# A change to a kernel

A Trainium2 kernel in raw Bass. Each change is traced through the code before it is run; then its result is given, and at the end why.

## The inputs

From the reference program:

~~~python
D_MODEL = 1024
BATCH = 1
SEQ = 512
DEPTH = 1
D_MIX = D_MODEL
EPS = 1e-6
ROPE_THETA = 10000.0
MLA_HEADS = 8
MLA_QK_NOPE = 64
MLA_QK_ROPE = 32
MLA_QK_DIM = MLA_QK_NOPE + MLA_QK_ROPE
MLA_V_DIM = 64
MLA_Q_RANK = 256
MLA_KV_RANK = 128
MLA_WIDTH = MLA_HEADS * MLA_V_DIM
ATTN_BLOCK = 128
RET_HEADS = 8
RET_HEAD_DIM = 64
RET_WIDTH = RET_HEADS * RET_HEAD_DIM
RET_CHUNK = 128
IN_SPLITS = (
    MLA_Q_RANK,
    MLA_KV_RANK,
    MLA_QK_ROPE,
    RET_WIDTH, RET_WIDTH, RET_WIDTH, RET_WIDTH,
)
IN_COLS = sum(IN_SPLITS)
PEER_HEADS = 8
PEER_N_KEYS = 128
PEER_N_EXPERTS = PEER_N_KEYS * PEER_N_KEYS
PEER_KEY_DIM = 256
PEER_HALF = PEER_KEY_DIM // 2
PEER_TOPK = 16
PEER_TOKEN_BLOCK = 128
DEPTH_2 = 2
N_MIXERS = 4
NORM_EPS = 1e-6
HEAD_DIM = 64
NEG_INF = -1e30
POOL_WINDOWS = (2, 4, 8, 16)
POOL_GROUP = D_MODEL // len(POOL_WINDOWS)
DIFF_HEADS = D_MODEL // (2 * HEAD_DIM)
DIFF_SUBLN_EPS = 1e-5
Q_BLOCK = 128
LRU_WIDTH = D_MODEL
LRU_BLOCKS = D_MODEL // HEAD_DIM
def setup_inputs(seed=0):
    out = dict(first_inputs(seed))
    for name, value in second_inputs(seed + 1).items():
        if name != "x":
            out[name + "_2"] = value
    return out
def setup_inputs(seed=0):
    import zlib
    import numpy as np
    out = dict(_drawn_inputs(seed))
    spreads = {}
    factors = {'g_q_norm': 8.0,
     'g_kv_norm': 3.652,
     'g_ret_norm': 11.146,
     'diff_lam_q1_2': 3.364,
     'ffn_conv_b_2': 4.471,
     'g_norm2': 4.142,
     'diff_lam_k2_2': 2.808}
    for name, (base, spread) in spreads.items():
        noise = np.random.default_rng([zlib.crc32(name.encode()), seed]).standard_normal(out[name].shape)
        drawn = base * np.exp(spread * noise) if base else spread * noise
        out[name] = jnp.asarray(drawn.astype(out[name].dtype))
    for name, factor in factors.items():
        out[name] = (out[name] * factor).astype(out[name].dtype)
    return out
~~~

## The kernel

This version passes the check below. Parts that the changes do not touch are left out, as marked.

~~~python
from contextlib import ExitStack
import numpy as np
import concourse.bass as bass
from concourse import mybir
F32 = mybir.dt.float32
F32R = mybir.dt.float32r
I32 = mybir.dt.int32
U32 = mybir.dt.uint32
ACT = mybir.ActivationFunctionType
ALU = mybir.AluOpType
AX = mybir.AxisListType.X
P = 128
# ... lines 13 to 17 left out
MLA_QK = NOPE + ROPE
RET_H, RET_D = 8, 64
PEER_H, PEER_KEYS, TOPK = 8, 128, 16
N_EXP = PEER_KEYS * PEER_KEYS
DIFF_H, HD = 8, 64
SUBLN_EPS = 1e-5
# ... lines 24 to 28 left out
PI_HI = float(np.float32(6.28125))
PI_MID = float(np.float32(TWO_PI - PI_HI))
PI_MID = float((np.float32(PI_MID).view(np.uint32) & np.uint32(0xFFFFF000)).view(np.float32))
PI_LO = float(np.float32(TWO_PI - PI_HI - PI_MID))
NEG = -1e30
FAR_BELOW = -3.0e38
PAIRS = 16 + 7 * 8 + 8
CHUNK, STAGES, SLOTS = 2048, 2, 4
C_LAT, C_KV, C_RQK, C_RG, C_RV = 0, 1, 2, 6, 8
C_UQ, C_UKV, C_OUT, C_QUERY, C_PEER = 10, 11, 12, 16, 24
PEER_STEPS = N_EXP // 256
C_V = C_PEER + PEER_STEPS
C_POOL = C_V + PEER_STEPS
C_FFN1 = C_POOL + 1
C_QKV = C_FFN1 + 2 * FT
C_WO = C_QKV + 12
C_FFN2 = C_WO + 4
C_END = C_FFN2 + 2 * FT
VEC = {}
for _name, _n in (("c", 8), ("b_ada", 48), ("g_norm1", 8), ("g_q", 2), ("g_kv", 1), ("g_ret", 4), ("g_norm2", 8),
                  ("g_final", 8), ("mix0", 8), ("mix1", 8), ("pool_scale", 8), ("subln", 1), ("ffn0", 8),
                  ("ffn1", 8), ("final", 8), ("conv0", 4 * FT), ("conv1", 4 * FT),
                  ("inv64", 1), ("inv96", 1), ("sign64", 1), ("sign96", 1)):
    VEC[_name] = (sum(n for _, n in VEC.values()), _n)
NVEC = sum(n for _, n in VEC.values())
ONES, IDENT, SWAP64, SWAP96, BLOCKMEAN, CAUSAL, IOTA = range(7)
NTAB = 7
TB = 32
SP = 128
TD = T - SP
SLOT_GROUPS = P // SP
ROUNDS = PEER_H * TOPK // SLOT_GROUPS
# ... lines 61 to 67 stand in the diff
GATE_AT = (5, 9, 13, 17)
INDEX_AT = (8, 12, 16, 18)
EXP_AT = (1, 5, 9, 13)
class Chain:
    def __init__(self, eng, sem):
        self.eng, self.sem, self.n = eng, sem, 0
    def __call__(self, ins):
        ins.then_inc(self.sem, 1)
        self.n = self.n + 1
        self.eng.wait_ge(self.sem, self.n)
def build(nc, A, O):
    out = O.get("out")
    with ExitStack() as ctx:
        def sb(name, shape, dt=F32, scope=ctx):
            return scope.enter_context(nc.sbuf_tensor("sb_" + name, shape, dt))
        def sem(name):
            return ctx.enter_context(nc.semaphore(name))
        def sems(stage, *names):
            return {n: sem(stage + "_" + n) for n in names}
        xT = sb("xT", [P, KT, T])
        hH = sb("hH", [P, KT, T], F32R)
        hL = sb("hL", [P, KT, T], F32R)
        stage = [sb(f"stage{i}", [P, CHUNK]) for i in range(STAGES)]
        wH = [sb(f"wH{i}", [P, CHUNK], F32R) for i in range(SLOTS)]
        wL = [sb(f"wL{i}", [P, CHUNK], F32R) for i in range(SLOTS)]
        vec = sb("vec", [P, NVEC])
        tab = sb("tab", [P, NTAB, P])
        mod = sb("mod", [P, 48])
        gain1 = sb("gain1", [P, KT])
        gain2 = sb("gain2", [P, KT])
        small = sb("small", [P, 16])
# ... lines 99 to 109 left out
        with ExitStack() as s1:
            ada = [sb(f"ada{i}", [P, CHUNK], scope=s1) for i in range(4)]
            ada_sum1 = sb("ada_sum1", [P, CHUNK], scope=s1)
# ... lines 113 to 130 left out
        with ExitStack() as s4:
            fromsel = sb("fromsel", [P, 3, TD], scope=s4)
# ... lines 133 to 135 left out
            row_at = sb("row_at", [P, ROUNDS], U32, scope=s4)
            row_gate = sb("row_gate", [P, ROUNDS], scope=s4)
            row_act = sb("row_act", [P, ROUNDS], scope=s4)
# ... lines 139 to 163 left out
        oneJ, oneI = [[scr[:, 4 * q + i, :].rearrange("p (t n) -> p t n", t=4) for i in range(4)] for q in range(2)]
        wa = [scr[:, m, 0:TD] for m in range(2)]
        gin = [scr[:, 2 + 2 * i:4 + 2 * i, 0:TD] for i in range(2)]
        both = tab[:, IDENT, :] if SLOT_GROUPS == 1 else sinkv[:, 0:SP]
# ... lines 168 to 193 left out
        s_ada = sems("ada", "silu", "exp", "summed", "cols", "mod")
        s_norm = sems("norm", "sq", "sum", "rec", "root", "xr", "t", "hi", "lo")
        NORMS = (("norm1", KT, 1), ("normq", 2, 1), ("normkv", 1, 1), ("norm2", KT, 1), ("final1", KT, 0),
                 ("mix0", KT, 0), ("ffn0", KT, 1), ("mix1", KT, 1), ("ffn1", KT, 1), ("final2", KT, 0))
        NORM_GAIN = {"normq": "g_q", "normkv": "g_kv", "final1": "g_final", "mix0": "mix0", "ffn0": "ffn0",
                     "mix1": "mix1", "ffn1": "ffn1", "final2": "final"}
        FOLDED = ("ffn0", "mix1", "ffn1")
        def norm_out(k):
            return scr[:, (7, 8, 0, 1)[k % 4], :]
        def norm_bank(name):
            return 3 if name in ("mix1", "ffn1") else 0 if name in ("final1", "final2") else 7
        def n_at(name, what):
            at = 0
            for n, tiles, split in NORMS:
                if n == name:
                    return at
                if what in ("rec", "root"):
                    at += 1
                elif what == "xr":
                    at += 0 if n in NORM_GAIN else tiles
                elif what == "t":
                    at += 0 if n in FOLDED or n == "mix0" else tiles
                else:
                    at += tiles * split if what in ("hi", "lo") else tiles
        s_tab = sems("ropetab", "arg", "sin", "signed")
        s_turn = sems("turn", "proj", "copied", "perm", "roped")
        s_rp = sems("rproj", "proj", "gate", "value")
        s_rt = sems("ret", "scores", "decayed", "y", "ycopied", "ld0", "ld1", "ld2", "ld3")
        s_rn = sems("retn", "mean", "cent", "sq", "var", "rec", "root", "scaled", "spread", "gexp", "gated", "yn", "hi", "lo")
        s_mr = sems("mrope", "proj", "copied", "perm", "roped", "kr")
        s_mk = sems("mkv", "k", "kcopied", "v", "vcopied")
        s_ma = sems("mla", "scores", "negmax", "exp", "probs", "trans", "pt", "o", "hi", "lo")
# ... lines 226 to 232 stand in the diff
            return 16 * (r // 4 + 1) + 4 * per * i
        s_e = sems("peer", "wg0", "wg1", "ga0", "ga1", "wa", "hi", "lo", "o", "added")
        s_p = sems("pool", "rooted", "gained", "final", "win", "hi", "lo", "proj", "added")
        s_f = sems("ffn", "proj", "conv", "gelu", "act", "hi", "lo", "o", "added")
        def f_at(l, what):
            return l * FT * {"proj": 2, "o": KT, "added": KT}.get(what, 1)
        s_dv = sems("dvals", "v", "copied", "root")
        s_da = sems("diff", "lam", "scores", "negmax", "exp", "probs", "trans", "at", "o")
        s_dn = sems("subln", "sq", "sum", "rec", "root", "eps", "scaled", "spread", "yn", "hi", "lo")
        v_chain = sem("v_chain")
        p_chain = sem("p_chain")
        stored = sem("stored")
        def load(sp, c, src, c0=None):
            k = c if c0 is None else c0
            n = src.shape[-1]
            if k >= STAGES:
                sp.wait_ge(w_split, c - (STAGES - 1))
            sp.dma_start(stage[k % STAGES][:, 0:n], src).then_inc(ld_stage[k % STAGES], 16)
        def landed(k, i=0, per=0):
            return 16 * (k // STAGES + 1) + i * (16 * per // STAGES)
        def split_hi(act, k, n=CHUNK, i=0, per=0):
            act.wait_ge(ld_stage[k % STAGES], landed(k, i, per))
            if k >= SLOTS:
                act.wait_ge(w_begun, k - SLOTS + 2 + i * per)
            act.activation(wH[k % SLOTS][:, 0:n], stage[k % STAGES][:, 0:n], ACT.Copy).then_inc(w_hi, 1)
        def split_lo(dve, k, n=CHUNK, i=0, per=0):
            dve.wait_ge(w_hi, k + 1 + i * per)
            dve.tensor_tensor(wL[k % SLOTS][:, 0:n], stage[k % STAGES][:, 0:n], wH[k % SLOTS][:, 0:n],
                              ALU.subtract).then_inc(w_split, 1)
        def chunk_len(k):
            if k == C_KV:
# ... lines 264 to 268 left out
            if k > C_FFN1 and k < C_QKV:
                return CHUNK if is_up(k - C_FFN1) else D
            if k > C_FFN2 and k < C_END:
                return CHUNK if is_up(k - C_FFN2) else D
            return CHUNK
        def is_up(r):
            return r == 0 or (r % 2 == 1 and r != 2 * FT - 1)
        def split_hi_at(act, k):
            if k < C_END:
                split_hi(act, k, chunk_len(k))
# ... lines 279 to 315 left out
        def _(sp):
# ... lines 317 to 320 left out
            sp.dma_start(tab[:, :, :], A["tables"]).then_inc(ld_const, 16)
# ... lines 322 to 350 left out
            for s in range(2):
                load(sp, C_PEER + s, A["u_l"][s])
            with sp.Fori(0, (PEER_STEPS - 4) // 4) as i:
                for q in range(4):
                    load(sp, C_PEER + 2 + q + 4 * i, A["u_l"][4 * i + q + 2], C_PEER + 2 + q)
            for s in range(PEER_STEPS - 2, PEER_STEPS):
                load(sp, C_PEER + s, A["u_l"][s])
            wd_i = wd.rearrange("b j i t -> j b i t")
            for par in range(2):
                sp.wait_ge(s_w[f"st{par}"], 16 * (NTB // 2))
            for par in range(2):
                sp.dma_start(wg[par][:, :, :, :], wd_i[:, :, 4 * par:4 * par + 4, :]).then_inc(s_e[f"wg{par}"], 16)
            def gate_load(s0, i=0):
                par = s0 % 2
                if s0 < 2:
                    sp.wait_ge(s_u[f"st{par}"], 16)
                else:
                    sp.wait_ge(s_e["wa"], 2 * (s0 - 1) + 8 * i)
                sp.dma_start(gin[par], gd[s0 + 4 * i]).then_inc(s_e[f"ga{par}"], 16)
            def spread_load(s0, i=0):
                par = (s0 // 2) % 2
                sp.wait_ge(s_e["wa"], 2 * (s0 - 2) + 8 * i)
                sp.dma_start(wg[par][:, :, :, :], wd_i[:, :, bass.ds(2 * s0 + 8 * i, 4), :]
                             ).then_inc(s_e[f"wg{par}"], 16)
# ... lines 375 to 379 left out
            for par in range(2):
                sp.wait_ge(s_u[f"st{par}"], 16 * (PEER_STEPS // 2))
# ... lines 382 to 411 left out
        def _(act):
            def norm(name, src, nkt, gains=None, shifts=None, dstH=None, dstL=None, ready=None, mod_at=None,
                     late=None, pairs=False, squared=None, beside=()):
                s = s_norm
                for k in range(nkt):
# ... lines 417 to 421 left out
                    if name in FOLDED and not late:
                        act.activation(dstH[:, k, :], src(k), ACT.Identity,
                                       scale=col(NORM_GAIN[name], k)).then_inc(s["hi"], 1)
                if late:
                    act.wait_ge(*late)
                    for k in range(nkt):
                        act.activation(dstH[:, k, :], src(k), ACT.Identity,
                                       scale=col(NORM_GAIN[name], k)).then_inc(s["hi"], 1)
# ... lines 430 to 439 left out
                if name in NORM_GAIN:
                    for k in range(nkt if dstH is not None else 0):
                        act.wait_ge(s["t"], n_at(name, "t") + k + 1)
                        act.activation(dstH[:, k, :], norm_out(k), ACT.Copy).then_inc(s["hi"], 1)
                    return
                for k in range(nkt):
# ... lines 446 to 449 left out
                    act.activation(d, scr[:, k % 2, :], ACT.Identity, scale=gains(k),
                                   bias=shifts(k)).then_inc(s["t"], 1)
                    act.wait_ge(s["t"], n_at(name, "t") + k + 1)
                    act.activation(dstH[:, k, :], d, ACT.Copy).then_inc(s["hi"], 1)
# ... lines 454 to 458 left out
            act.activation(sc1[:, :], col("c", 0, 8), ACT.Exp, scale=-1.0).then_inc(s_ada["exp"], 1)
# ... lines 460 to 470 left out
            for t in range(4):
# ... lines 472 to 475 left out
                act.activation(lat[0:n, t, :], ps[0:n, t % 2, :], ACT.Copy).then_inc(s_turn["copied"], 1)
            for t in range(8):
# ... lines 478 to 480 left out
                act.activation(qk[:, t, :], ps[:, t % 2, :], ACT.Copy).then_inc(s_turn["copied"], 1)
# ... lines 482 to 484 left out
            act.wait_ge(s_turn["copied"], 4)
            norm("normq", lambda k: lat[:, k, :], 2)
            for t in range(4):
# ... lines 488 to 490 left out
                act.activation(rg[:, t, :], ps[:, t % 2, :], ACT.Copy).then_inc(s_rp["gate"], 1)
# ... lines 492 to 498 left out
            for m in range(4):
# ... lines 500 to 503 left out
                act.activation(qk[:, m, :], ps[:, 4 + m % 2, :], ACT.Copy).then_inc(s_rt["ycopied"], 1)
                if m == 0:
                    act.wait_ge(s_rn["gated"], 1)
# ... lines 507 to 513 left out
            for m in range(4):
                act.wait_ge(s_rn["yn"], m + 1)
                act.activation(hH[:, 4 + m, :], qk[:, m, :], ACT.Copy).then_inc(s_rn["hi"], 1)
            act.wait_ge(s_rn["lo"], 4)
            for k in range(2):
                act.activation(qnH[:, k, :], lat[:, k, :], ACT.Copy).then_inc(s_norm["hi"], 1)
            act.activation(kvH[:, 0, :], lat[:, 2, :], ACT.Copy).then_inc(s_norm["hi"], 1)
            for h in range(MLA_H):
                act.wait_ge(s_mr["proj"], h + 1)
                act.activation(qh[0:MLA_QK, h, :], ps[0:MLA_QK, h % 2, :], ACT.Copy).then_inc(s_mr["copied"], 1)
            split_hi_at(act, C_OUT)
            for h in range(MLA_H):
                act.wait_ge(s_mk["k"], h + 1)
                act.activation(kh[0:NOPE, h, :], ps[0:NOPE, h % 2, :], ACT.Copy).then_inc(s_mk["kcopied"], 1)
            split_hi_at(act, C_OUT + 1)
            def mla_pt(u):
# ... lines 530 to 533 left out
                act.activation(scr[:, 2:2 + qt + 1, qt * P:(qt + 1) * P],
                               ps[:, 2 + u % 2, 0:(qt + 1) * P].rearrange("p (k n) -> p k n", n=P),
                               ACT.Copy).then_inc(s_ma["pt"], 1)
                if qt == 0 and h >= 1 and h % 2 == 0:
                    mla_hi(h // 2 - 1)
            def mla_hi(m):
                act.wait_ge(s_ma["o"], 2 * m + 2)
                act.activation(hH[:, m, :], ps[:, 4 + m % 2, :], ACT.Copy).then_inc(s_ma["hi"], 1)
            for u in range(MLA_H * TT):
# ... lines 543 to 546 left out
                act.activation(scr[:, u % 2, 0:n], ps[:, u % 2, 0:n], ACT.Exp, bias=stats[:, 1, u:u + 1],
                               scale=MLA_QK ** -0.5, accum_out=stats[:, 2, u:u + 1]).then_inc(s_ma["exp"], 1)
# ... lines 549 to 557 left out
                 ready=(s_wo["added"], 0), mod_at=4)
            def keys_copy(t):
                act.wait_ge(s_q["scores"], t + 1)
                if t >= 2:
                    act.wait_ge(s_q["top"], t - 1)
                act.activation(sc_k[t % 2][:, :, :], ps[:, 2 + t % 2, :].rearrange("p (a n) -> p a n", n=P),
                               ACT.Copy).then_inc(s_q["scopied"], 1)
            for t in range(16):
                if t % 2 == 0:
                    split_hi_at(act, C_QUERY + t // 2 + 2)
                act.wait_ge(s_q["proj"], t + 1)
                if t >= 2:
                    act.wait_ge(s_q["scores"], t - 1)
                act.activation(qp[t % 2][:, :], ps[:, t % 2, :], ACT.Copy).then_inc(s_q["copied"], 1)
                if t >= 1:
                    keys_copy(t - 1)
            keys_copy(15)
            act.wait_ge(s_g["tok"], 1)
            act.activation(tok[:, :], ps[:, 6:8, :].rearrange("p b n -> p (b n)"), ACT.Copy).then_inc(s_g["copied"], 1)
            def gate_exp(tt):
                act.wait_ge(s_q["negbest"], tt + 1)
                act.activation(best[:, :, :], best[:, :, :], ACT.Exp).then_inc(s_q["gexp"], 1)
            def selection_copy(n, r):
                act.wait_ge(s_q["trans"], n - 2)
                act.activation(fromsel[:, r, (n // 3 - 1) * P:n // 3 * P], ps[:, 4 + r, 0:P],
                               ACT.Copy).then_inc(s_q["tcopied"], 1)
            def unit_gelu(s0, m, i=0):
                act.wait_ge(s_u["a"], 2 * s0 + m + 1 + 8 * i)
                if m == 0 and s0 >= 2:
                    act.wait_ge(s_u[f"st{s0 % 2}"], 16 * (s0 // 2) + 32 * i)
                act.activation(ga[s0 % 2][:, m, :], ps[:, 2 * (s0 % 2) + m, 0:TD], ACT.Gelu).then_inc(s_u["gelu"], 1)
# ... lines 589 to 594 stand in the diff
                    act.wait_ge(s_w[f"st{par}"], 16 * i)
                act.wait_ge(s_w["prod"], g0 + 1 + 16 * i)
                act.activation(wst[par][:, :, 4 * (g0 % (TB // 4)):4 * (g0 % (TB // 4)) + 4],
                               ps[:, 4 + g0 % 4, :].rearrange("p (t i) -> p i t", t=4),
                               ACT.Copy).then_inc(s_w["copied"], 1)
                if g0 % (TB // 4) == TB // 4 - 1:
                    act.wait_ge(s_w["copied"], g0 + 1 + 16 * i)
                    act.dma_start(wd[g0 // (TB // 4) + 2 * i], wst[par][:, :, :]).then_inc(s_w[f"st{par}"], 16)
            for s in range(W_FIRST):
                split_hi(act, C_PEER + s + 2)
                for tt in range(1, TT):
                    if GATE_AT[tt] == s:
                        selection_copy(3 * tt, 2)
                    if INDEX_AT[tt] == s:
                        selection_copy(3 * tt + 1, 0)
                        selection_copy(3 * tt + 2, 1)
                for m in range(2):
                    unit_gelu(s, m)
                unit_store(s)
                for tt in range(TT):
                    if EXP_AT[tt] == s:
# ... lines 616 to 623 stand in the diff
                    unit_store(W_FIRST + q, i)
            with act.Fori(0, (PEER_STEPS - W_END) // 4 - 1) as i:
                for q in range(4):
                    split_hi(act, C_PEER + W_END + 2 + q, CHUNK, i, 4)
                    for m in range(2):
                        unit_gelu(W_END + q, m, i)
                    unit_store(W_END + q, i)
            def peer_act(s0, i=0, has_split=True):
                if has_split and s0 >= 2:
                    split_hi(act, C_V + s0 + 2, CHUNK, i, 4)
                for m in range(2):
                    act.wait_ge(s_e["wa"], 2 * s0 + m + 1 + 8 * i)
                    if s0 >= 2:
                        act.wait_ge(s_e["o"], s0 - 1 + 4 * i)
                    act.activation(waH[s0 % 2][m][:, :], wa[m], ACT.Copy).then_inc(s_e["hi"], 1)
            for s in range(PEER_STEPS - 4, PEER_STEPS):
                split_hi(act, C_PEER + s + 2)
                for m in range(2):
                    unit_gelu(s, m)
                unit_store(s)
                if s >= PEER_STEPS - 2:
                    peer_act(s - PEER_STEPS + 2)
            split_hi(act, C_V + 2)
            split_hi(act, C_V + 3)
            act.wait_ge(s_g["used"], ROUNDS)
            act.activation(row_act[:, :], row_act[:, :], ACT.Gelu).then_inc(s_g["gelu"], 1)
            with act.Fori(0, PEER_STEPS // 4 - 1) as i:
                for q in range(4):
                    peer_act(2 + q, i)
            for s in range(PEER_STEPS - 2, PEER_STEPS):
                peer_act(s, has_split=s + 2 < PEER_STEPS)
            for k in range(3):
                split_hi_at(act, C_POOL + k)
            for k in range(KT):
# ... lines 658 to 661 left out
                act.activation(scr[:, 2 * (k % 2) + 1, :], xT[:, D_ORDER[k], :], ACT.Square,
                               scale=col("g_final", D_ORDER[k])).then_inc(s_norm["sq"], 1)
# ... lines 664 to 667 left out
            for k in range(KT):
                act.wait_ge(s_norm["t"], n_at("final1", "t") + k + 1)
                act.activation(xT[:, k, :], xT[:, k, :], ACT.Identity, scale=col("g_final", k)).then_inc(s_p["gained"], 1)
            for g in range(len(WINDOWS)):
                act.wait_ge(s_p["win"], g + 1)
                act.activation(hH[:, 2 * g:2 * g + 2, :], window(g), ACT.Copy).then_inc(s_p["hi"], 1)
            def ffn_act(l, c, s0, i=0, has_a=True, splits=2):
                s = s_f
                for q in range(splits):
                    k = c + 2 * s0 + 1 + q
                    split_hi(act, k, CHUNK if is_up(k - c) else D, i, 4)
# ... lines 679 to 687 left out
                act.activation(faH[s0 % 2][:, :], fa[s0 % 2][:, :], ACT.Copy).then_inc(s["hi"], 1)
            def ffn_scalar(l, c):
                ffn_act(l, c, 0, splits=0)
                split_hi(act, c + 2, D)
# ... lines 692 to 706 left out
            for t in range(16):
# ... lines 708 to 710 left out
                act.activation(dqk[:, t, :], ps[:, t % 2, :], ACT.Copy).then_inc(s_turn["copied"], 1)
# ... lines 712 to 715 left out
            def diff_at(u):
# ... lines 717 to 720 left out
                act.activation(scr[:, 5:9, qt * P:(qt + 1) * P],
                               ps[:, 4 + u % 2, :].rearrange("p (k n) -> p k n", n=P),
                               ACT.Copy).then_inc(s_da["at"], 1)
                if qt == 0 and h >= 1:
                    diff_y(h - 1)
            def diff_y(h):
                act.wait_ge(s_da["o"], h + 1)
                act.activation(dqk[:, h, :], ps[:, 6 + h % 2, :], ACT.Copy)
                act.activation(dqk[:, 8 + h, :], ps[:, 6 + h % 2, :], ACT.Square).then_inc(s_dn["sq"], 1)
            for u in range(DIFF_H * TT):
# ... lines 731 to 733 left out
                for c in range(2):
                    act.activation(scr[:, 2 * (u % 2) + c, :], ps[:, 2 * (u % 2) + c, :], ACT.Exp,
                                   bias=dstat[:, 1, u, c:c + 1], scale=HD ** -0.5,
# ... lines 737 to 743 left out
            act.activation(scr[0:DIFF_H, 5, :], ps[0:DIFF_H, 1, :], ACT.Square,
                           scale=SUBLN_EPS ** 0.5).then_inc(s_dn["eps"], 1)
            act.wait_ge(s_dn["rec"], 1)
            act.activation(scr[0:DIFF_H, 1, :], scr[0:DIFF_H, 0, :], ACT.Sqrt).then_inc(s_dn["root"], 1)
            for h in range(DIFF_H):
                act.wait_ge(s_dn["yn"], h + 1)
                act.activation(hH[:, h, :], dqk[:, h, :], ACT.Copy).then_inc(s_dn["hi"], 1)
# ... lines 751 to 758 left out
        def _(dve):
# ... lines 760 to 845 left out
            def gain(g, scale, name):
                chain(dve.tensor_scalar(g[:, :], scale, 1.0, None, ALU.add))
# ... lines 848 to 869 left out
            chain(dve.tensor_copy(sinkv[:, 22:24], tab[:, BLOCKMEAN, 0:P:RET_D]))
# ... lines 871 to 890 left out
            for w in range(RET_H // 2 * TT):
# ... lines 892 to 902 left out
                if w in (4, 8):
                    b = w // 4 - 1
                    dve.wait_ge(s_rn["gexp"], b + 1)
                    dve.tensor_tensor(rg[:, 2 * b:2 * b + 2, :], rg[:, 2 * b:2 * b + 2, :], gate,
                                      ALU.mult).then_inc(s_rn["gated"], 1)
# ... lines 908 to 915 left out
            chain(dve.tensor_copy(decay[0][0:RET_H, :].rearrange("p (h n) -> p h n", n=RET_D),
                                  tab[0:RET_H, IDENT, 0:RET_H].unsqueeze(2).broadcast_to([RET_H, RET_H, RET_D])))
# ... lines 918 to 921 left out
            var, recip, root, scale = (scr[0:RET_H, q, :] for q in (1, 2, 3, 4))
# ... lines 923 to 926 left out
            chain(dve.tensor_tensor(scale, var, root, ALU.mult))
            chain(dve.scalar_tensor_tensor(scale, scale, -0.5, root, ALU.mult, ALU.mult))
            dve.scalar_tensor_tensor(scale, scale, 1.5, root, ALU.add, ALU.mult).then_inc(s_rn["scaled"], 1)
# ... lines 930 to 959 left out
            for u in range(MLA_H * TT):
# ... lines 961 to 964 left out
                chain(dve.tensor_tensor(diag, diag, tab[:, CAUSAL, :], ALU.add))
# ... lines 966 to 1001 left out
            def column(t, r, i, per):
                return t[:, r:r + 1] if isinstance(i, int) else t[:, bass.ds(r + per * i, 1)]
# ... lines 1004 to 1007 left out
            def row_sum(r, i=0, per=0):
                dve.wait_ge(s_g[f"ld{r % 4}"], row_landed(ROUNDS + r, i, per))
                dve.wait_ge(s_g["used"], ROUNDS + r + per * i)
                dve.scalar_tensor_tensor(tok[:, :], rows[r % 4][:, :], column(row_act, r, i, per), tok[:, :],
                                         ALU.mult, ALU.add).then_inc(s_g["used"], 1)
            def early_dots(tt, j):
                n = 4 * (tt - 2) + j
                for r in range(ROUNDS_A * n // 8, ROUNDS_A * (n + 1) // 8) if tt >= 2 else ():
                    row_dot(r)
            def row_places():
                for g in range(SLOT_GROUPS):
                    at, own = slice(g * SP, (g + 1) * SP), slice(g * ROUNDS, (g + 1) * ROUNDS)
                    chain(dve.tensor_copy(row_gate[at, :], chosen[0:SP, 2, own]))
                    op = dve.scalar_tensor_tensor(row_at[at, :], chosen[0:SP, 0, own], float(PEER_KEYS),
# ... lines 1022 to 1024 left out
                op.then_inc(s_g["at"], 1)
                dve.wait_ge(s_g["at"], 1)
# ... lines 1027 to 1031 left out
            for tt in range(TT):
# ... lines 1033 to 1038 left out
                split_lo(dve, C_PEER + 2 + 4 * tt)
# ... lines 1040 to 1049 left out
                dve.tensor_scalar(second[:, :, :], posf[:, 0], 1.0, 8.0, ALU.is_equal, ALU.mult)
                chain(dve.scalar_tensor_tensor(last[:, :, :], posf[:, 0], 9.0, posf[:, 1], ALU.is_equal, ALU.mult))
# ... lines 1052 to 1060 left out
                split_lo(dve, C_PEER + 3 + 4 * tt)
                early_dots(tt, 1)
                iota = tab[:, IOTA, 0:TOPK].unsqueeze(1).broadcast_to([P, PEER_H * TOPK, TOPK])
                for half in range(2):
                    dve.tensor_tensor(picks[half], iota, posf[:, half].rearrange("p h k -> p (h k)").unsqueeze(2)
                                      .broadcast_to([P, PEER_H * TOPK, TOPK]), ALU.is_equal).then_inc(v_chain, 1)
                chain.n += 2
                split_lo(dve, C_PEER + 4 + 4 * tt)
                early_dots(tt, 2)
                dve.wait_ge(v_chain, chain.n)
                f = topf[:, tt, :, :].rearrange("p (h two) a -> p h two a", two=2)
                for half in range(2):
                    e4 = picks[half].rearrange("p (h k) a -> p h k a", h=PEER_H)
                    op = dve.tensor_tensor(e4, e4, f[:, :, half, :].unsqueeze(2)
                                           .broadcast_to([P, PEER_H, TOPK, TOPK]), ALU.mult)
                chain(op)
                dve.wait_ge(s_q["gexp"], tt + 1)
                chain(dve.tensor_reduce(gsum[:, 0, :], best[:, :, :], AX, ALU.add))
                chain(dve.reciprocal(gsum[:, 1, :], gsum[:, 0, :]))
                if tt >= 2:
                    dve.wait_ge(s_q["trans"], 3 * (tt - 1) - 2)
                dve.tensor_tensor(chosen[:, 2, :].rearrange("p (h k) -> p h k", k=TOPK), best[:, :, :],
                                  gsum[:, 1, :].unsqueeze(2).broadcast_to([P, PEER_H, TOPK]),
                                  ALU.mult).then_inc(s_q["chosen"], 1)
                split_lo(dve, C_PEER + 5 + 4 * tt)
                early_dots(tt, 3)
                dve.wait_ge(s_q["chosen"], 3 * tt + 1)
            key_indices(TT - 1)
            for k in range(4 * TT + 2, W_FIRST + 2):
                split_lo(dve, C_PEER + k)
            dve.wait_ge(s_q["tcopied"], 3 * (TT - 1))
            iota4 = tab[:, IOTA, :].unsqueeze(1).broadcast_to([P, 4, P])
            def hits(g0, i=0, first=False):
                par = g0 % 4
                if not first:
# ... lines 1096 to 1107 stand in the diff
                    if g == 1:
                        split_lo(dve, C_PEER + W_FIRST + 2 + q)
                for r in range(ROUNDS_B // 4):
                    row_dot(ROUNDS_A + ROUNDS_B // 4 * q + r)
            with dve.Fori(1, (W_END - W_FIRST) // 4) as i:
                for q in range(4):
                    for g in range(4):
                        hits(4 * q + g, i)
                        if g == 1:
                            split_lo(dve, C_PEER + W_FIRST + 2 + q, CHUNK, i, 4)
                    for r in range(ROUNDS_W // 4):
                        row_dot(ROUNDS_A + ROUNDS_B + ROUNDS_W // 4 * (q - 4) + r, i, ROUNDS_W)
            with dve.Fori(0, (PEER_STEPS - W_END) // 4 - 1) as i:
                for q in range(4):
                    split_lo(dve, C_PEER + W_END + 2 + q, CHUNK, i, 4)
                    for r in range(ROUNDS_C * q // 4, ROUNDS_C * (q + 1) // 4):
                        row_dot(FIRST_C + r, i, ROUNDS_C)
            def peer_dve(s0, i=0, has_split=True):
                if has_split and s0 >= 2:
                    split_lo(dve, C_V + s0 + 2, CHUNK, i, 4)
                par = (s0 // 2) % 2
                dve.wait_ge(s_e[f"wg{par}"], 16 * (s0 // 4 + 1) + 16 * i)
                dve.wait_ge(s_e[f"ga{s0 % 2}"], 16 * (s0 // 2 + 1) + 32 * i)
                for m in range(2):
                    if s0 >= 1:
                        dve.wait_ge(s_e["lo"], 2 * s0 + m - 1 + 8 * i)
                    dve.tensor_tensor(wa[m].rearrange("p (b t) -> p b t", b=NTB),
                                      gin[s0 % 2][:, m, :].rearrange("p (b t) -> p b t", b=NTB),
                                      wg[par][:, :, 2 * (s0 % 2) + m, :], ALU.mult).then_inc(s_e["wa"], 1)
                for m in range(2):
                    dve.wait_ge(s_e["hi"], 2 * s0 + m + 1 + 8 * i)
                    dve.tensor_tensor(waL[s0 % 2][m][:, :], wa[m], waH[s0 % 2][m][:, :],
                                      ALU.subtract).then_inc(s_e["lo"], 1)
            dve.wait_ge(s_w["prod"], TD // 4)
            for q in range(4):
# ... lines 1143 to 1145 left out
                for r in range(ROUNDS_L * q // 4, ROUNDS_L * (q + 1) // 4):
                    row_dot(ROUNDS - ROUNDS_L + r)
# ... lines 1148 to 1152 left out
            if SLOT_GROUPS == 2:
                chain(dve.tensor_tensor(both, tab[:, IDENT, 0:SP], tab[:, IDENT, SP:P], ALU.add))
# ... lines 1155 to 1158 left out
            with dve.Fori(0, PEER_STEPS // 4 - 2) as i:
                for q in range(4):
                    peer_dve(6 + q, i)
                    for r in range(ROUNDS_V // 4):
                        row_sum(6 + ROUNDS_V // 4 * q + r, i, ROUNDS_V)
            for s in range(PEER_STEPS - 2, PEER_STEPS):
                peer_dve(s, has_split=s + 2 < PEER_STEPS)
                for r in range(5):
                    row_sum(ROUNDS - 5 * (PEER_STEPS - s) + r)
# ... lines 1168 to 1235 left out
            def ffn_dve(l, c, s0, i=0, has_a=True, splits=2, has_o=True):
# ... lines 1237 to 1242 left out
                for q in range(2):
                    k = c + 2 * s0 + 1 + q
                    if q < splits:
                        split_lo(dve, k, CHUNK if is_up(k - c) else D, i, 4)
# ... lines 1247 to 1249 left out
                if has_a:
                    b0 = VEC[f"conv{l}"][0]
                    def cv(j):
                        if isinstance(i, int):
                            return vec[:, b0 + 4 * s0 + j:b0 + 4 * s0 + j + 1]
                        return vec[:, bass.ds(b0 + 4 * s0 + j + 8 * i, 1)]
# ... lines 1256 to 1299 left out
            for j in range(16):
# ... lines 1301 to 1307 left out
                dve.tensor_scalar(dv[:, tt, c * 256:(c + 1) * 256], ps[:, 4 + j % 2, 0:256], small[:, 8 + tt:9 + tt],
                                  None, ALU.mult).then_inc(s_dv["copied"], 1)
            for q in range(2):
                op = dve.tensor_tensor_reduce(out=sinkv[:, 0:HD], in0=lams[:, 2 * q, :], in1=lams[:, 2 * q + 1, :],
                                              scale=1.0, scalar=0.0, op0=ALU.mult, op1=ALU.add,
# ... lines 1313 to 1322 left out
            chain(dve.tensor_copy(rope_d[0:DIFF_H, :, :].rearrange("p a (b n) -> p (a b) n", n=P),
                                  tab[0:DIFF_H, IDENT, 0:DIFF_H].unsqueeze(2).broadcast_to([DIFF_H, DIFF_H, P])))
# ... lines 1325 to 1340 left out
            var, recip, root, scale = (scr[0:DIFF_H, q, :] for q in (2, 0, 1, 4))
# ... lines 1342 to 1346 left out
            chain(dve.tensor_tensor(scale, var, root, ALU.mult))
            chain(dve.scalar_tensor_tensor(scale, scale, -0.5 * (1.0 - LAM_INIT), root, ALU.mult, ALU.mult))
            dve.scalar_tensor_tensor(scale, scale, 1.5 * (1.0 - LAM_INIT), root, ALU.add,
# ... lines 1350 to 1366 left out
        def _(pool):
# ... lines 1368 to 1377 left out
            pool.wait_ge(s_g["at"], 1)
            for r in range(2 * ROUNDS):
                if r >= 4:
                    pool.wait_ge(s_g["used"], r - 3)
                pool.indirect_dma_start(rows[r % 4][:, :], None, A["u_rows" if r < ROUNDS else "v_rows"],
                                        bass.IndirectOffsetOnAxis(ap=row_at[:, r % ROUNDS:r % ROUNDS + 1], axis=0)
# ... lines 1384 to 1410 left out
        def _(pe):
            def norm(name, nkt):
                s = s_norm
                for k in range(nkt):
                    pe.wait_ge(s["sq"], n_at(name, "sq") + k + 1)
                    pe.matmul(ps[:, norm_bank(name), :], tab[:, ONES, :], scr[:, k % 2, :], start=k == 0,
# ... lines 1417 to 1423 left out
            def mod_cols(bank, first, weights, n):
                for f in range(n):
                    m = pe.matmul(ps[:, bank, first + f:first + f + 1], weights[:, f * P:(f + 1) * P],
                                  tab[:, ONES, 0:1], start=True, stop=True)
# ... lines 1428 to 1433 left out
            for t in range(4):
                if t % 2 == 0:
                    chunk(C_LAT + t // 2)
                if t >= 2:
                    pe.wait_ge(s_turn["copied"], t - 1)
# ... lines 1439 to 1444 left out
            for t in range(9):
                if t < 8:
                    if t % 2 == 0:
                        chunk(C_RQK + t // 2)
                    if t >= 2:
                        pe.wait_ge(s_turn["copied"], 4 + t - 1)
                    else:
                        pe.wait_ge(s_turn["copied"], t + 3)
                    tile(C_RQK + t // 2, t % 2, ps[:, t % 2, :], s_turn["proj"])
                if t >= 1:
                    pe.wait_ge(s_turn["copied"], 4 + t)
                    if t >= 3:
                        pe.wait_ge(s_turn["roped"], t - 2)
                    pe.matmul(ps[:, 2 + (t - 1) % 2, :], tab[:, SWAP64, :], qk[:, t - 1, :], start=True,
# ... lines 1459 to 1510 left out
            for m in range(4):
                pe.wait_ge(s_rt["ycopied"], m + 1)
                pe.matmul(ps[:, (0, 1, 6, 7)[m], :], tab[:, BLOCKMEAN, :], qk[:, m, :], start=True,
# ... lines 1514 to 1522 left out
            pe.wait_ge(s_turn["copied"], 4)
            pe.wait_ge(s_rn["rec"], 1)
            pe.matmul(ps[0:MLA_QK, 2, :], tab[0:MLA_QK, SWAP96, 0:MLA_QK], lat[0:MLA_QK, 3, :], start=True,
# ... lines 1526 to 1528 left out
            for h in range(MLA_H + 1):
                if h < MLA_H:
                    if h >= 2:
                        pe.wait_ge(s_mr["copied"], h - 1)
                    product(pe, C_UQ, ps[0:MLA_QK, h % 2, :], slice(h * MLA_QK, (h + 1) * MLA_QK), 2,
                            MLA_H * MLA_QK, qnH, qnL, s_mr["proj"], h == 0)
                if h >= 1:
                    pe.wait_ge(s_mr["copied"], h)
# ... lines 1537 to 1540 left out
                    pe.matmul(ps[0:MLA_QK, 2 + h % 2, :], tab[0:MLA_QK, SWAP96, 0:MLA_QK], qh[0:MLA_QK, h - 1, :],
# ... lines 1542 to 1560 left out
            def mla_rest(u):
# ... lines 1562 to 1565 left out
                for k in range(qt + 1):
                    m = pe.transpose(ps[:, 2 + u % 2, k * P:(k + 1) * P], scr[:, u % 2, k * P:(k + 1) * P],
                                     tab[:, IDENT, :])
# ... lines 1569 to 1598 left out
                    pe.wait_ge(s_wo["added"], t - 3)
                tile(C_OUT + t // 2, t % 2, ps[:, t % 4, :], s_wo["proj"])
            norm("norm2", KT)
            pe.wait_ge(s_q["keys"], 16)
            def key_scores(t):
                pe.wait_ge(s_q["copied"], t + 1)
                if t >= 2:
                    pe.wait_ge(s_q["scopied"], t - 1)
                for tt in range(TT):
                    m = pe.matmul(ps[:, 2 + t % 2, tt * P:(tt + 1) * P], qp[t % 2][:, tt * P:(tt + 1) * P],
                                  keysT[:, t % 2, :], start=True, stop=True)
                m.then_inc(s_q["scores"], 1)
            for t in range(16):
                if t % 2 == 0:
                    chunk(C_QUERY + t // 2)
                if t >= 2:
                    pe.wait_ge(s_q["copied"], t - 1)
                tile(C_QUERY + t // 2, t % 2, ps[:, t % 2, :], s_q["proj"], halves_of("norm2") if t == 0 else None)
                if t >= 1:
                    key_scores(t - 1)
            key_scores(15)
            for k in range(KT):
                for g in range(SLOT_GROUPS):
                    dst = ps[g * SP:(g + 1) * SP, 6 + k // 4, k % 4 * P:(k % 4 + 1) * P]
                    pe.matmul(dst, hH[:, k, 0:SP].bitcast(F32), tab[:, IDENT, :], start=True, stop=False)
                    m = pe.matmul(dst, hL[:, k, 0:SP].bitcast(F32), tab[:, IDENT, :], start=False, stop=True)
            m.then_inc(s_g["tok"], 1)
            pe.wait_ge(s_g["copied"], 1)
            def selection(n, r):
                pe.wait_ge(s_q["chosen"], n + 1)
                if n >= 6:
# ... lines 1630 to 1636 stand in the diff
                    m = pe.matmul(ps[:, 4 + g0 % 4, q * P:(q + 1) * P], oneJ[g0 % 4][:, q, :], oneI[g0 % 4][:, q, :],
                                  start=True, stop=True)
                m.then_inc(s_w["prod"], 1)
            def unit(s0, m, i=0):
                if m == 0:
                    chunk(C_PEER + s0, i, 4)
                if s0 >= 2:
                    pe.wait_ge(s_u["gelu"], 2 * (s0 - 2) + m + 1 + 8 * i)
                if isinstance(i, int) and s0 == 1:
                    pe.wait_ge(s_q["scopied"], 15 + m)
                product(pe, C_PEER + s0, ps[:, 2 * (s0 % 2) + m, 0:TD], slice(m * P, (m + 1) * P), KT, 256,
                        hH[:, :, SP:T], hL[:, :, SP:T], s_u["a"], m == 0)
            for s in range(W_FIRST):
                for tt in range(1, TT):
                    if GATE_AT[tt] == s:
                        selection(3 * tt, 2)
                    if INDEX_AT[tt] == s:
                        selection(3 * tt + 1, 0)
                        selection(3 * tt + 2, 1)
                for m in range(2):
                    unit(s, m)
            for q in range(4):
                for m in range(2):
                    unit(W_FIRST + q, m)
                    for g in range(2):
                        spread_four(4 * q + 2 * m + g, first=q == 0)
            with pe.Fori(1, (W_END - W_FIRST) // 4) as i:
                for q in range(4):
                    for m in range(2):
                        unit(W_FIRST + q, m, i)
                        for g in range(2):
# ... lines 1668 to 1674 left out
            def peer_pe(s0, i=0, first=False, last=False):
# ... lines 1676 to 1680 left out
                for n, d in enumerate(D_ORDER):
                    if last and n == 1:
                        pe.wait_ge(s_g["used"], 2 * ROUNDS)
                    if last and n >= 1:
                        gathered(D_ORDER[n - 1])
                    if first and n == 0:
                        pe.wait_ge(s_w["copied"], TD // 4)
# ... lines 1688 to 1702 left out
            for k in range(KT):
                for q in range(2):
# ... lines 1705 to 1707 left out
                    pe.matmul(ps[:, 4 + q, :], tab[:, ONES, :], scr[:, 2 * (k % 2) + q, :], start=k == 0,
# ... lines 1709 to 1721 left out
            def ffn_pe(l, c, s0, i=0, has_a=True, has_o=True):
# ... lines 1723 to 1733 left out
                if has_o:
# ... lines 1735 to 1737 left out
                    par = (s0 - 1) % 2
                    for d in range(KT):
# ... lines 1740 to 1742 left out
                        three(pe, ps[:, 4 + d % 4, :], wH[k % SLOTS][:, cols], wL[k % SLOTS][:, cols], faH[par][:, :],
                              faL[par][:, :], True, True, d == 0).then_inc(s["o"], 1)
# ... lines 1745 to 1756 left out
            for t in range(17):
                if t < 16:
                    if t % 2 == 0:
                        chunk(C_QKV + t // 2)
                    if t >= 2:
                        pe.wait_ge(s_turn["copied"], 12 + t - 1)
                    tile(C_QKV + t // 2, t % 2, ps[:, t % 2, :], s_turn["proj"], halves_of("mix1") if t == 0 else None)
                if t >= 1:
                    pe.wait_ge(s_turn["copied"], 12 + t)
# ... lines 1766 to 1769 left out
                    pe.matmul(ps[:, 2 + (t - 1) % 2, :], tab[:, SWAP64, :], dqk[:, t - 1, :], start=True,
                              stop=True).then_inc(s_turn["perm"], 1)
            for j in range(16):
# ... lines 1773 to 1775 left out
                if j >= 2:
                    pe.wait_ge(s_dv["copied"], j - 1)
# ... lines 1778 to 1784 left out
                if j == 0:
                    pe.wait_ge(s_turn["roped"], 8 + 1)
                    for q in range(TT):
                        m = pe.matmul(ps[:, 6, q:q + 1], scr[0:1, 6, q * P:(q + 1) * P], tab[0:1, ONES, 0:1],
# ... lines 1789 to 1791 left out
            pe.wait_ge(s_dv["copied"], 16)
            def diff_rest(u):
                h, qt = u // TT, u % TT
                pe.wait_ge(s_da["probs"], u + 1)
                if u >= 2:
                    pe.wait_ge(s_da["at"], u - 1)
                for k in range(TT):
                    m = pe.transpose(ps[:, 4 + u % 2, k * P:(k + 1) * P], scr[:, 2 * (u % 2), k * P:(k + 1) * P],
                                     tab[:, IDENT, :])
# ... lines 1801 to 1803 left out
            def diff_out(h):
                pe.wait_ge(s_da["at"], TT * (h + 1))
# ... lines 1806 to 1824 left out
            for qt in range(TT):
                pe.transpose(ps[0:DIFF_H, 1, qt * P:(qt + 1) * P], dstat[:, 2, qt:DIFF_H * TT:TT, 0], tab[:, IDENT, :])
# ... lines 1827 to 1850 left out
def constants():
# ... lines 1852 to 1867 left out
    tables[:, IOTA] = p[None, :]
# ... lines 1869 to 1879 left out
def layout(inputs):
# ... lines 1881 to 1907 left out
    up = g["ffn_w_up_2"].reshape(2, KT, P, 2, FT, P).transpose(0, 4, 2, 1, 3, 5).reshape(2, FT, P, CHUNK)
    a = {
# ... lines 1910 to 1928 left out
        "v_l": g["expert_v"][0].reshape(PEER_STEPS, 2, P, D).transpose(0, 2, 1, 3).reshape(PEER_STEPS, P, CHUNK),
        "pool_l": g["pool_w_2"][0].reshape(4, 2, P, 256).transpose(2, 0, 1, 3).reshape(P, CHUNK),
# ... lines 1931 to 1950 left out
~~~

## The check

Each version is built for the chip and then run in the instruction-level simulator with its race detector on. The run must end, and the outputs must be finite and agree with the reference within bounds. A version can fail by a data race, a semaphore race, a deadlock, NaN or inf, wrong values, a read of memory that it has not written, or a refusal by the build. The simulator fills memory that was never written with NaN and refuses most reads of bytes that still belong to an earlier tile.

## Change 1, to the kernel above

~~~diff
--- before.py
+++ after.py
@@ -61,7 +61,7 @@
 NTB = TD // TB
 W_FIRST = 20
 W_END = W_FIRST + TD // 16
-ROUNDS_A, ROUNDS_B, ROUNDS_W, ROUNDS_C, ROUNDS_L, ROUNDS_V = 20, 12, 8, 12, 8, ROUNDS // 16
+ROUNDS_A, ROUNDS_B, ROUNDS_W, ROUNDS_C, ROUNDS_L, ROUNDS_V = 0, 12, 12, 12, 8, ROUNDS // 16
 FIRST_C = ROUNDS_A + ROUNDS_B + ROUNDS_W * ((W_END - W_FIRST) // 4 - 1)
 assert FIRST_C + ROUNDS_C * ((PEER_STEPS - W_END) // 4 - 1) + ROUNDS_L == ROUNDS
 D_ORDER = (4, 5, 6, 7, 0, 1, 2, 3)
@@ -226,7 +226,7 @@
         s_wo = sems("wout", "proj", "added")
         s_q = sems("query", "keys", "proj", "copied", "scores", "scopied", "top", "negbest", "gexp", "chosen",
                    "trans", "tcopied")
-        s_w = sems("wbuild", "hits", "prod", "copied", "st0", "st1")
+        s_w = sems("wbuild", "hits", "gated", "prod", "copied", "st0", "st1")
         s_u = sems("units", "a", "gelu", "st0", "st1")
         s_g = sems("rows", "tok", "copied", "at", "ld0", "ld1", "ld2", "ld3", "used", "gelu", "out")
         def row_landed(r, i=0, per=0):
@@ -589,6 +589,11 @@
             def unit_store(s0, i=0):
                 act.wait_ge(s_u["gelu"], 2 * s0 + 2 + 8 * i)
                 act.dma_start(gd[s0 + 4 * i], ga[s0 % 2][:, :, :]).then_inc(s_u[f"st{s0 % 2}"], 16)
+            def gated(g0, i=0):
+                act.wait_ge(s_w["hits"], 2 * g0 + 1 + 32 * i)
+                for t in range(4):
+                    act.activation(oneI[g0 % 4][:, t, :], oneI[g0 % 4][:, t, :], ACT.Copy,
+                                   scale=fromsel[:, 2, bass.ds(4 * g0 + t + 64 * i, 1)]).then_inc(s_w["gated"], 1)
             def spread_copy(g0, i=0):
                 par = (g0 // (TB // 4)) % 2
                 if g0 % (TB // 4) == 0:
@@ -616,8 +621,11 @@
                         gate_exp(tt)
             with act.Fori(0, (W_END - W_FIRST) // 4) as i:
                 for q in range(4):
-                    split_hi(act, C_PEER + W_FIRST + 2 + q, CHUNK, i, 4)
                     for m in range(2):
+                        for g in range(2):
+                            gated(4 * q + 2 * m + g, i)
+                        if m == 0:
+                            split_hi(act, C_PEER + W_FIRST + 2 + q, CHUNK, i, 4)
                         unit_gelu(W_FIRST + q, m, i)
                         for g in range(2):
                             spread_copy(4 * q + 2 * m + g, i)
@@ -1096,12 +1104,8 @@
                     dve.wait_ge(s_w["prod"], g0 - 3 + 16 * i)
                 def picked(r):
                     return fromsel[:, r, bass.ds(4 * g0 + 64 * i, 4)].unsqueeze(2).broadcast_to([P, 4, P])
-                dve.tensor_tensor(oneJ[par], iota4, picked(1), ALU.is_equal)
-                for t in range(4):
-                    at = bass.ds(4 * g0 + t + 64 * i, 1)
-                    op = dve.tensor_scalar(oneI[par][:, t, :], tab[:, IOTA, :], fromsel[:, 0, at], fromsel[:, 2, at],
-                                           ALU.is_equal, ALU.mult)
-                op.then_inc(s_w["hits"], 1)
+                dve.tensor_tensor(oneI[par], iota4, picked(0), ALU.is_equal).then_inc(s_w["hits"], 1)
+                dve.tensor_tensor(oneJ[par], iota4, picked(1), ALU.is_equal).then_inc(s_w["hits"], 1)
             for q in range(4):
                 for g in range(4):
                     hits(4 * q + g, first=q == 0)
@@ -1630,7 +1634,8 @@
                     pe.wait_ge(s_q["tcopied"], n - 5)
                 pe.transpose(ps[:, 4 + r, 0:P], chosen[:, r, :], tab[:, IDENT, :]).then_inc(s_q["trans"], 1)
             def spread_four(g0, i=0, first=False):
-                pe.wait_ge(s_w["hits"], g0 + 1 + 16 * i)
+                pe.wait_ge(s_w["hits"], 2 * g0 + 2 + 32 * i)
+                pe.wait_ge(s_w["gated"], 4 * g0 + 4 + 64 * i)
                 if not first:
                     pe.wait_ge(s_w["copied"], g0 - 3 + 16 * i)
                 for q in range(4):
~~~

### Trace

1. The diff, hunk by hunk.
   - Constants: ROUNDS_A goes 20→0 and ROUNDS_W 8→12. This touches the row-dot schedule and the waits on `s_g`.
   - Semaphores: `s_w` gains "gated".
   - ACT: a new `gated` scales `oneI[g0 % 4]` (in scr) in place by a column of `fromsel[:, 2]`, four increments of "gated" per group.
   - ACT loop: two `gated` calls precede each unit half, and `split_hi` moves behind the first pair.
   - DVE `hits`: two `is_equal` operations, oneI then oneJ, each incrementing "hits". The gate multiply is gone.
   - PE `spread_four`: waits on hits at 2·g0+2+32i and on gated at 4·g0+4+64i.

2. Sizes. T = 512, SP = 128, TD = 384, SLOT_GROUPS = 1, ROUNDS = 128, PEER_STEPS = 64, W_END = 20 + 24 = 44. The spread loop has 6 trips of 16 groups, so 96 groups, equal to TD // 4.

3. Do the row dots still cover 0..127 once each?
   - `early_dots` runs `range(0, 0)`, so nothing.
   - The static trip makes 3q + r: 0..11.
   - The Fori index is 12 + 3(q−4) + r + 12i. At i=1, q=0 that is 12; at i=5, q=3, r=2 it is 71.
   - FIRST_C = 0 + 12 + 60 = 72. Four trips of 12 reach 119, and ROUNDS_L gives 120..127. The assert sum is 72 + 48 + 8 = 128.

   Each index occurs once.

4. Do the slot and landing counts hold under the symbolic i? The base is 0..11 and per is 12, a multiple of 4, so `r % 4` names the right slot. `16 * (r // 4 + 1) + 4 * per * i` for row 12 (base 0, i=1) is 16 + 48 = 64, and row 12 is the fourth load into slot 0: 4·16 = 64. For row 71 (base 11, i=5) it is 48 + 240 = 288, and 71//4 + 1 = 18, times 16 = 288. Equal. The body of `row_dot` is left out.

5. Can later dots starve the gathers? Pool waits `used` ≥ r − 3, so it parks after four gathers until DVE consumes row 0 in the first spread trip. DVE's row 0 needs only the first landed load, which needs `at`; rows 0..3 need no use. ACT's wait for `used` ≥ 128 comes after the spread loop, and the printed consumers of the dots all lie there. No cycle.

6. Hits counts. Group n = g0 + 16i now gives increments 2n+1 (oneI) and 2n+2 (oneJ).
   - n=0: gated waits 1, PE waits 2.
   - i=1, g0=0: DVE brings 33 and 34; ACT waits 1+32 = 33, PE waits 2+32 = 34.
   - Last, i=5, g0=15 (n=95): ACT waits 31+160 = 191, PE 192 = 2·96.

   All increments come from DVE, whose queue the Trainium skill's PSUM page states to be strict FIFO, so 2n+1 can only mean that oneI of group n is complete.

7. Gated counts. Group n reaches 4n+4. PE waits 4·g0 + 4 + 64i: 4, 68 at i=1, and 384 at the end. ACT runs `act.Fori(0, 6)` with g0 = 4q + 2m + g over 0..15, the same order as PE. The final 384 is below `16 * (PEER_STEPS // 2)` = 512, which other semaphores reach.

8. Is in-place scaling raced by PE or DVE? ACT reads and writes `oneI[g0 % 4][:, t, :]` after oneI's increment. PE multiplies after all four gated increments and after oneJ's. DVE rewrites the slot under `dve.wait_ge(s_w["prod"], g0 - 3 + 16 * i)`, that is after the product of group n−4, which itself waited for that group's gating. The four activations touch disjoint 128-column blocks, and none reads another's output. The chain prod(n−4) → hits(n) → gated(n) → prod(n) closes the slot.

9. Does ACT read its own `fromsel[:, 2]` writes too early? A pointer scalar written by the same engine can be read stale: the Trainium skill's VectorE page records this even for a ScalarE `scale` operand, without a semaphore. The writes are `selection_copy(3 * tt, 2)` at s = 5, 9, 13, 17 (tt 1..3 only), each raising tcopied. DVE executes `dve.wait_ge(s_q["tcopied"], 3 * (TT - 1))` = 9, which is all nine copies, before the first `hits`. ACT's first gated waits on a hits increment made after that. The round trip through DVE orders it. Columns: 4·15 + 3 + 64·5 = 383, inside TD.

10. Is there a deadlock from the moved `split_hi`? Per q, DVE runs hits 4q, 4q+1, then `split_lo(W_FIRST+2+q)`, then hits 4q+2, 4q+3. ACT runs gated 4q, 4q+1, then that `split_hi`. hits 4q+1 precedes `split_lo` on DVE, so gated never waits on the split behind it. gated 4q+2 follows `split_hi`, which is what `split_lo` wants.

11. The PE side. `hits(4q+1)` needs the product of 4q−3, which PE issues in step q−1 and whose gated was issued in ACT's step q−1. hits 4q+3 needs 4q−1, likewise in q−1. PE's `spread_four(4q)` needs copied ≥ 4q−3, from ACT's step q−1. `unit_gelu(q, 0)` needs PE's unit, which follows `spread_four(4q−1)`, gated by ACT one half earlier. `split_hi` waits w_begun at k−2, a chunk of step q−1. Every edge points backward, for q=0 as well since `first` skips the DVE and PE waits.

12. Operands. The activation has an fp32 SBUF input and output [P,128] and a [P,1] scale at a register-held column. The Trainium skill's ScalarE page allows scale as a per-partition pointer. Other scaled activations here use Identity, whereas this one is Copy with a pointer scale; the page's formula func(scale·in + bias) covers it, with no exception for Copy printed. The dynamic offset on ACT's scale is the least witnessed point; DVE used the same expression as a scalar before.

13. Values. oneI is 0 or 1, and times the gate this gives 0 or the gate exactly, as the removed `is_equal, mult` did. Picked(0) feeds oneI and picked(1) feeds oneJ as before.

14. Reuse of scr by `wa` and `gin`. DVE writes wa after `prod` ≥ 96, which implies all gating done. The printed SP waits on `st` follow copied, hence prod, hence gated. The instructions before the gate loads are printed with those `st` waits first.

15. Weighing. No count, slot or order fails. The riskiest new access is ACT's in-place scaling with a `fromsel[:, 2]` pointer, closed by `act.wait_ge(s_w["hits"], 2 * g0 + 1 + 32 * i)` behind DVE's tcopied wait. The remaining doubt is acceptance of a register-offset pointer scale with Copy, and the hidden body of `row_dot`. The forecast is a pass.

Verdict before the run: it passes the check (chance of passing: 82 in 100).

### Result

The version passed the check. It also gave the right result on a Trainium2 chip.

## Why change 1 passed

A near version deadlocked:

~~~text
DeadlockException: Deadlock detected!
simulate(): machine quiescent with 34 timeline(s) still parked — deadlock:
  core 0 I-10985: parked on SemWait { wait: SyncWait { sync_type: semaphore, id: 187, ant_name: Some("wbuild_gated"), wait_mode: sem_ge_imm, wait_value: Some(4), wait_reg: None }, receive_overhead_ns: 29 }
  core 0 I-1348: parked on SemWait { wait: SyncWait { sync_type: semaphore, id: 188, ant_name: Some("wbuild_prod"), wait_mode: sem_ge_reg, wait_value: None, wait_reg: Some("Activation_tmp_1345") }, receive_overhead_ns: 8 }
[cut]
~~~

From that version to this one:

~~~diff
--- before.py
+++ after.py
@@ -622,6 +622,9 @@
             with act.Fori(0, (W_END - W_FIRST) // 4) as i:
                 for q in range(4):
-                    split_hi(act, C_PEER + W_FIRST + 2 + q, CHUNK, i, 4)
                     for m in range(2):
+                        for g in range(2):
+                            gated(4 * q + 2 * m + g, i)
+                        if m == 0:
+                            split_hi(act, C_PEER + W_FIRST + 2 + q, CHUNK, i, 4)
                         unit_gelu(W_FIRST + q, m, i)
                         for g in range(2):
~~~

The easiest break was the new three-engine handshake. PE now needs `pe.wait_ge(s_w["gated"], 4 * g0 + 4 + 64 * i)` before each product, and ACT alone raises that semaphore, four times per `gated` call. It holds because the ACT loop calls `gated(4 * q + 2 * m + g, i)` twice in each half, ahead of that half's `unit_gelu` and `spread_copy`. Group n = g0 + 16i therefore ends at 4n + 4, and its copy waits on a product whose gating ACT has already done. `split_hi` sits after the first two calls; DVE issues the hits of 4q and 4q+1 before the `split_lo` that needs that split, so no wait runs backward.

The near version differs only by those lines: `gated` is not called, so nothing increments the semaphore. Its message shows a wait on `wbuild_gated` at 4, which is PE's wait for group 0. I-1348 is parked on `wbuild_prod` with an Activation register: likely ACT's wait in `spread_copy` for the product PE never makes.

The deciding rule comes from the code: a wait needs an increment that is not itself blocked behind that wait. The chip run was also right.

The trace in hindsight. The forecast was right; steps 7, 10 and 11 decided it, by counting 4n + 4 against four increments per call and ordering the calls against `split_hi`, the products and the copies.

Step 9 is false in "at s = 5, 9, 13, 17 (tt 1..3 only)": `range(1, TT)` takes `GATE_AT` at 9, 13 and 17. Its nine copies and the threshold 9 stand.

Step 12 is false in "Other scaled activations here use Identity": `ACT.Square` takes `scale=col(...)` and `ACT.Exp` takes constant scales. Its doubt, a Copy with a register-offset pointer scale, is settled by the build, the pass and the chip run.

Steps 4 and 5 leaned on the unprinted body of `row_dot`; step 14 on unprinted `gate_load` calls.

To carry over. When a stage moves to another engine with its own semaphore, find the calls that raise it inside the loop, count them against the consumer's threshold, and check that each call precedes every wait on that engine which depends on that call's own consumer.
